# A change to a kernel

A Trainium2 kernel in Tile for eight cores. Each change is traced through the code before it is run; then its result is given, and at the end why.

## The inputs

From the reference program:

~~~python
D_MODEL = 1024
BATCH = 1
SEQ = 1024
DEPTH = 1
A_WIDTH = D_MODEL // 2
A_HEAD = 64
A_HEADS = A_WIDTH // A_HEAD
A_DECAY_RANK = 64
A_ICLR_RANK = 64
A_GATE_RANK = 128
GN_EPS = 64e-5
B_WIDTH = D_MODEL // 2
B_BLOCKS = 8
B_BLOCK = B_WIDTH // B_BLOCKS
CONV_WIDTH = 4
LRU_C = 8.0
IN_COLS = 3 * A_WIDTH + 2 * B_WIDTH + 2 * D_MODEL
N_GROUPS = 4
EXPERTS_PER_GROUP = 8
N_EXPERTS = N_GROUPS * EXPERTS_PER_GROUP
TOP_K = 2
D_EXPERT = 256
EPS = 1e-6
kernel_name = 'hybrid_rwkv7_rglru_hmoe_adaln'
~~~

The reference program's inputs, by name, type and shape, before any split over the cores:

~~~text
x: bfloat16 [1, 1024, 1024]
c: bfloat16 [1, 1024]
w_ada: bfloat16 [1, 1024, 6144]
b_ada: bfloat16 [1, 6144]
g_mix: bfloat16 [1, 1024]
w_in: bfloat16 [1, 1024, 4608]
mu_rkv: bfloat16 [1, 1536]
mu_wag: bfloat16 [1, 3, 1024]
w0: bfloat16 [1, 512]
w1: bfloat16 [1, 1024, 64]
w2: bfloat16 [1, 64, 512]
a0: bfloat16 [1, 512]
a1: bfloat16 [1, 1024, 64]
a2: bfloat16 [1, 64, 512]
g1: bfloat16 [1, 1024, 128]
g2: bfloat16 [1, 128, 512]
k_k: bfloat16 [1, 512]
k_a: bfloat16 [1, 512]
r_k: bfloat16 [1, 8, 64]
lnx_g: bfloat16 [1, 512]
lnx_b: bfloat16 [1, 512]
conv_w: bfloat16 [1, 4, 1, 512]
conv_b: bfloat16 [1, 512]
w_rgate: bfloat16 [1, 8, 64, 64]
b_rgate: bfloat16 [1, 512]
w_igate: bfloat16 [1, 8, 64, 64]
b_igate: bfloat16 [1, 512]
lam: bfloat16 [1, 512]
p_a: bfloat16 [1, 512, 1024]
p_b: bfloat16 [1, 512, 1024]
w_out: bfloat16 [1, 1024, 1024]
g_ffn: bfloat16 [1, 1024]
w_rg: bfloat16 [1, 1024, 4]
b_rg: bfloat16 [1, 4]
w_re: bfloat16 [1, 1024, 32]
b_re: bfloat16 [1, 32]
w1e: bfloat16 [1, 32, 1024, 256]
w3e: bfloat16 [1, 32, 1024, 256]
w2e: bfloat16 [1, 32, 256, 1024]
g_final: bfloat16 [1024]
w_ada_f: bfloat16 [1024, 2048]
b_ada_f: bfloat16 [2048]
~~~

## The kernel

This version passes the check below. Parts that the changes do not touch are left out, as marked.

~~~python
import math
from concourse import mybir
import concourse.bass as bass
from concourse.libnrt import PhysicalAddress
from concourse.replica_groups import get_dma_mask_from_physical, logical_to_physical_core_id
from concourse.kernels.custom_comms.mesh import tile_mesh_alltoall_device, tile_mesh_allgather_device
A = mybir.AluOpType
F = mybir.ActivationFunctionType
BF = mybir.dt.bfloat16
F32 = mybir.dt.float32
I32 = mybir.dt.int32
U32 = mybir.dt.uint32
ALLC = ("core_a", "core_b", "hbm")
G8 = [list(range(8))]
CW = 0.5 * math.exp(-0.5)
OFFS = {'Aak': 20512,
 'Arb': 166944,
 'Ark': 168992,
 'Bt': 177184,
 'FT': 171040,
 'Gs': 140288,
 'H8': 88576,
 'Kt': 179232,
 'Lh': 32768,
 'M': 129024,
 'N': 148480,
 'No32': 162848,
 'No64': 164896,
 'Nt': 160800,
 'Pa': 195616,
 'Pb': 160800,
 'Pi': 61536,
 'Pm': 150528,
 'Psi': 146432,
 'Q0': 193568,
 'Q1': 197664,
 'Q2': 171040,
 'Qt0': 195616,
 'Qt1': 199712,
 'Qt2': 146432,
 'R': 146432,
 'Ro': 30816,
 'Sc': 28736,
 'St': 81920,
 'T1': 171040,
 'T1t': 173088,
 'T2': 201760,
 'T3': 160800,
 'T4': 173088,
 'T5': 148480,
 'T5t': 197664,
 'T6t': 162848,
 'Tt2': 148480,
 'Tt3': 129024,
 'Tt4': 193568,
 'Vt': 175136,
 'W': 86528,
 'X': 142336,
 'Y': 152608,
 'Y0': 158752,
 'ar': 138240,
 'av': 131072,
 'b16': 81504,
 'b1hl': 127136,
 'b2row': 36864,
 'b32': 142336,
 'bb': 28736,
 'bias': 211104,
 'blk': 208032,
 'bon': 129024,
 'bq': 146432,
 'brf': 210336,
 'brt': 25216,
 'bt0': 62304,
 'bt1': 62816,
 'bt_': 53344,
 'btmp': 28992,
 'bu0': 62560,
 'bu1': 63072,
 'c4': 44032,
 'ca': 37216,
 'cen': 133632,
 'chl': 181280,
 'csum': 38912,
 'cur': 45088,
 'cv': 210752,
 'cwa': 43008,
 'cws': 50240,
 'cwt': 44288,
 'cwv': 44160,
 'cx': 31808,
 'dg': 114688,
 'dl': 20544,
 'eg': 36864,
 'eid': 38912,
 'eidi': 50304,
 'eps': 211072,
 'ev': 16384,
 'fo0': 38912,
 'fo1': 39936,
 'fs': 102400,
 'fsq': 30720,
 'g1row': 126976,
 'g2row': 32768,
 'g2s': 143744,
 'gat': 154656,
 'gb': 152608,
 'gbn': 138240,
 'gbs': 33184,
 'gc': 36960,
 'ge': 36864,
 'gf': 33152,
 'gg': 131072,
 'gl': 156704,
 'gq': 32896,
 'h2b': 40960,
 'h2t': 32768,
 'hb': 203808,
 'heT0': 49152,
 'heT1': 49664,
 'hhl': 134144,
 'hin': 211200,
 'ho': 16416,
 'id2': 209376,
 'idb': 208864,
 'idf': 207520,
 'idx': 50176,
 'io11': 210944,
 'io128': 133120,
 'io20': 210848,
 'j128': 210496,
 'jofs': 211168,
 'k2': 156704,
 'kf': 18464,
 'kkn': 22592,
 'kt_': 18464,
 'la': 26688,
 'lane': 35968,
 'lg': 53344,
 'lm': 44032,
 'lnb': 160800,
 'lnk': 20544,
 'lp': 30784,
 'lt': 40960,
 'lv': 86016,
 'lw': 18464,
 'lwF': 61536,
 'm01': 140288,
 'm018': 210624,
 'm1g': 63328,
 'm1s': 61792,
 'm1t': 36896,
 'm2g': 210144,
 'm2s': 65536,
 'm2t': 4096,
 'm4': 44288,
 'mNb': 142592,
 'mT32': 143104,
 'mT64': 143360,
 'mTR': 80480,
 'mTb': 142848,
 'mg': 81920,
 'mhalf': 81888,
 'mhl': 90112,
 'minc': 81248,
 'mix': 122880,
 'mk': 138240,
 'mlow': 61792,
 'mod1': 127008,
 'mod2': 140288,
 'mt': 133632,
 'mup': 62048,
 'nid': 79968,
 'oh': 32768,
 'onesb': 209632,
 'onesf': 207008,
 'pab': 32768,
 'rbias': 131072,
 'rcv': 0,
 'rkk': 160800,
 'rs0': 127168,
 'rstd': 127200,
 'rt': 44416,
 'rv': 34816,
 's1': 127104,
 's2row': 38912,
 'sc_': 32768,
 'sdat': 35712,
 'sfrow': 36864,
 'sge': 32896,
 'sh01': 131072,
 'sh10': 83968,
 'shrow': 34816,
 'slot': 33024,
 'sq2': 98304,
 'sqd': 134144,
 'sqk': 22592,
 'sqs': 122912,
 'ss': 127072,
 'ssum': 35712,
 'sv': 2048,
 't8': 44480,
 'ta': 24640,
 'tg': 114688,
 'th0': 47104,
 'th1': 48128,
 'th_c': 37184,
 'thr': 211136,
 'ti': 129024,
 'tile_f': 36000,
 'tl': 27712,
 'tmq0': 24640,
 'tmq1': 20544,
 'tmq2': 22560,
 'toh': 35520,
 'tr': 0,
 'ustr': 209888,
 'v1a': 61536,
 'v1b': 209120,
 'v1t': 208544,
 'v1u': 88064,
 'v2': 81760,
 'v2d': 28736,
 'vals': 35904,
 'vc': 36896,
 'vct': 37152,
 'vid': 211008,
 'w13': 0,
 'w2a': 65536,
 'w2s': 143616,
 'wa1': 32800,
 'wa2': 32800,
 'wgc0': 81920,
 'wgc1': 90112,
 'wgc2': 98304,
 'wgc3': 106496,
 'whi': 74848,
 'win': 69728,
 'wl': 118816,
 'wlo': 129024,
 'wout': 49152,
 'wrf': 205856,
 'wrg': 80992,
 'wrs': 138240,
 'wrt': 24640,
 'x1T': 32768,
 'x1t': 94208,
 'xT': 0,
 'x_sb': 16416,
 'xc': 24640,
 'xc2': 26688,
 'xch': 16416,
 'xg0': 181280,
 'xg1': 183328,
 'xg2': 185376,
 'xg3': 187424,
 'xg4': 189472,
 'xgT0': 38912,
 'xgT1': 40960,
 'xm0': 24640,
 'xm1': 114688,
 'xm2': 118784,
 'xo': 28736,
 'xown': 191520,
 'ya': 88064,
 'yb': 162848,
 'yc': 81920,
 'yrv': 122880,
 'ysd': 142336,
 'ysq': 164896,
 'yt0': 43008,
 'yt1': 45056,
 'zer': 158752}
def input_shard_spec():
    c1 = (None, ALLC)
    return {
        "w0": c1, "a0": c1, "k_k": c1, "k_a": c1, "r_k": (None, ALLC, None), "lnx_g": c1, "lnx_b": c1,
        "conv_w": (None, None, None, ALLC), "conv_b": c1, "b_rgate": c1, "b_igate": c1, "lam": c1,
        "w2": (None, None, ALLC), "a2": (None, None, ALLC), "g2": (None, None, ALLC),
        "w_rgate": (None, ALLC, None, None), "w_igate": (None, ALLC, None, None),
    }
def kernel(tc, ins, outs):
    nc = tc.nc
    V, S, PE, PL, SY = nc.vector, nc.scalar, nc.tensor, nc.gpsimd, nc.sync
    pid = nc.partition_id()
    ins = {k: v[:] for k, v in ins.items()}
    outs = [o[:] for o in outs]
    with tc.sbuf_pool(name="sb", bufs=1) as sb, tc.psum_pool(name="ps", bufs=8) as pp:
        def T(name, shape, dt=F32):
            return sb.tile(shape, dt, name=name, tag=name, offset=OFFS[name])
        ps_n = [0]
        def PS(dt=F32):
            ps_n[0] += 1
            return pp.tile([128, 512 if dt == F32 else 1024], dt, name="ps%d" % ps_n[0], tag="ps")
        H = [slice(0, 64), slice(64, 128)]
        mm = PE.matmul
        with tc.manual_schedule():
            row = lambda ap: ap.flatten().rearrange("(r c) -> r c", c=128)
            off = {}
            def vec_tile(name, src, eng):
                o = 0
                t = T(name, [sum(k for _, k in src), 128], BF)
                for n, k in src:
                    off[n] = (name, o)
                    eng.dma_start(out=t[o:o + k, :], in_=row(ins[n]))
                    o += k
                return t
            vc = vec_tile("vc", [("c", 8)], SY)
            wa1 = T("wa1", [128, 8, 256], BF)
            wada = ins["w_ada"][0].rearrange("(k p) c -> p k c", p=128)
            S.dma_start(out=wa1[:], in_=wada[:, :, bass.ds(pid * 256, 256)])
            x_sb = T("x_sb", [128, 8, 1024], BF)
            def xload(i):
                SY.dma_start(out=x_sb[:, 2 * i:2 * i + 2, :], in_=ins["x"][0, i * 256:(i + 1) * 256, :].rearrange("(a p) d -> p a d", p=128))
            xload(0)
            v1a = vec_tile("v1a", [("g_mix", 8), ("b_ada", 48), ("mu_wag", 24)], SY)
            xload(1)
            m1s = T("m1s", [128, 2])
            wv = ins["w_in"][0].rearrange("(k p) c -> p k c", p=128)
            win = T("win", [128, 8, 5, 64], BF)
            wl = T("wl", [128, 8, 256], BF)
            def late_loads():
                gate = nc.dram_tensor("gate_m1", [128, 2], F32)
                SY.dma_start(out=gate[:], in_=m1s[:])
                for q in (0, 1):
                    SY.dma_start(out=win[:, :, q, :], in_=wv[:, :, bass.ds(pid * 64 + 512 * q, 64)])
                xload(2)
                xload(3)
                for n, lo, hi in (("w1", 0, 64), ("a1", 64, 128), ("g1", 128, 256)):
                    SY.dma_start(out=wl[:, :, lo:hi], in_=ins[n][0].rearrange("(k p) c -> p k c", p=128))
                for q in (3, 2, 4):
                    SY.dma_start(out=win[:, :, q, :], in_=wv[:, :, bass.ds(pid * 64 + 512 * q, 64)])
# ... lines 333 to 346 left out
            V.memset(xT[:, :, 0:1], 0.0)
            cur = T("cur", [128, 4, 516])
            V.memset(cur[0:64, :, 0:4], 0.0)
            idb = T("idb", [128, 128], BF)
            V.tensor_copy(idb[:], idf[:])
# ... lines 352 to 358 left out
            VCA = lambda n, lo, hi: (v1t if off[n][0] == "v1a" else v1u)[:, off[n][1] + lo:off[n][1] + hi]
            VC = lambda n, j=0: VCA(n, 8 * j, 8 * j + 8)
# ... lines 361 to 366 left out
            V.tensor_copy(chl[:, :, 0], ca[:])
            V.tensor_tensor(chl[:, :, 1], ca[:], chl[:, :, 0], A.subtract)
            def xtrans(i):
                pt = PS(BF)
                for k in range(8):
                    PE.transpose(pt[:, k * 128:(k + 1) * 128], x_sb[:, i, k * 128:(k + 1) * 128], idb[:])
                V.tensor_copy(xT[:, :, 1 + i * 128:1 + (i + 1) * 128], pt[:].rearrange("p (k c) -> p k c", k=8))
# ... lines 374 to 376 left out
            def xsq(i, eng):
                if eng is S:
                    S.activation(sqs[:], x_sb[:, i, :], F.Square, accum_out=ss[:, i:i + 1])
                else:
                    V.scalar_tensor_tensor(sqd[:], x_sb[:, i, :], 1.0, x_sb[:, i, :], A.mult, A.mult, accum_out=ss[:, i:i + 1])
# ... lines 382 to 402 left out
            for i, n in enumerate(v2n):
                c2[n] = i
                SY.dma_start(out=v2[i:i + 1, :], in_=ins[n].flatten().rearrange("(r c) -> r c", c=64))
            c2["conv"] = 11
            SY.dma_start(out=v2[11:15, :], in_=ins["conv_w"][0, :, 0, :])
            c2["mu"] = 15
# ... lines 409 to 468 left out
            V.scalar_tensor_tensor(mT32[:], mup[:], -1.0, b32f, A.mult, A.mult)
            V.scalar_tensor_tensor(mT64[:], mup[:], -1.0, mT32[:], A.mult, A.subtract)
            V.tensor_tensor(mT32[:], mT32[:], mTb[:], A.subtract)
            V.tensor_scalar(mTR[:, 0, :], mup[:], -1.0, None, A.mult)
            V.tensor_copy(mTR[:, 1, :], minc[:])
# ... lines 474 to 479 left out
            V.tensor_copy(b1hl[:, :, 0], b1)
            V.tensor_tensor(b1hl[:, :, 1], b1, b1hl[:, :, 0], A.subtract)
            whi = T("whi", [128, 8, 320], BF)
            wlo = T("wlo", [128, 8, 320], BF)
            def wscale(k, lo, hi):
                wk = win[:, k, lo:hi, :].rearrange("p q c -> p (q c)")
                S.activation(whi[:, k, lo * 64:hi * 64], wk, F.Copy, scale=s1[:, k:k + 1])
                V.scalar_tensor_tensor(wlo[:, k, lo * 64:hi * 64], wk, s1[:, k:k + 1], whi[:, k, lo * 64:hi * 64], A.mult, A.subtract)
            for k in range(4):
                wscale(k, 0, 2)
            for i in range(4, 8):
                xtrans(i)
                wscale(i, 0, 2)
            gb = T("gb", [128, 512])
            def project_units(q):
                pq = PS()
                n = 0
                for k in range(8):
                    for w in (whi, wlo):
                        for h in range(2):
                            mm(pq[H[h], :], w[:, k, q * 64:(q + 1) * 64], xT[:, k, 1 + h * 512:1 + (h + 1) * 512], start=n == 0, stop=n == 15)
                        n += 1
                    yield pq
            def adv(g, n):
                for _ in range(n):
                    p = next(g)
                return p
            def project(q):
                return adv(project_units(q), 8)
            def ev_mul(q, pq):
                V.tensor_tensor(cur[:, q, 4:516], pq[:], R[:], A.mult)
            def ev_bias(q):
                S.activation(cur[:, q, 4:516], cur[:, q, 4:516], F.Identity, bias=bias[:, q:q + 1])
            def ev_halo(q):
                V.tensor_copy(cur[64:128, q, 0:4], cur[0:64, q, 512:516])
            def evict(q, pq):
                ev_mul(q, pq)
                ev_bias(q)
                ev_halo(q)
# ... lines 519 to 545 left out
            R = T("R", [128, 512])
# ... lines 547 to 559 left out
            for kk in K2:
                V.tensor_tensor(ho[:, kk, 0], ho[:, kk, 0], mk[:, bass.ds(pid * 128, 1)].to_broadcast([128, 4]), A.mult)
                V.tensor_tensor(dl[:, kk, :], ho[:, kk, 0:128], ho[:, kk, 1:129], A.subtract)
            for j, kr in ((0, range(0, 4)), (0, range(4, 8)), (2, range(4, 8))):
                for k in kr:
# ... lines 565 to 577 left out
            def lora(kk):
                for j in (1, 0):
                    for k in range(kk.start, kk.stop):
                        mm(pL[H[j], 0:128], lwF[:, k, H[j]], xm[j][:, k, :], start=k == 0, stop=k == 7)
                for k in range(kk.start, kk.stop):
                    mm(pG_[:, 0:128], lwF[:, k, 128:256], xm[2][:, k, :], start=k == 0, stop=k == 7)
# ... lines 584 to 588 left out
            V.tensor_copy(bt[:], pb[:, 0:10])
            bias = T("bias", [128, 5])
            bv = bt[:].rearrange("p (a b) -> p a b", b=2)
            V.tensor_tensor(bias[:], bv[:, :, 0], bv[:, :, 1], A.add)
            pv2 = PS(BF)
            PE.transpose(pv2[:, 0:18], v2d[:], idb[0:18, 0:18])
            lora(K2[1])
            ev_mul(1, pq1)
            ev_bias(1)
            cv = T("cv", [128, 18])
            V.tensor_copy(cv[:], pv2[:, 0:18])
            CV = lambda n, j=0: cv[:, c2[n] + j:c2[n] + j + 1]
            cx = T("cx", [128, 16])
            V.tensor_scalar(cx[:, 0:3], cv[:, c2["mu"]:c2["mu"] + 3], -1.0, 1.0, A.mult, A.add)
            ev_mul(0, pq0)
            ev_bias(0)
            mix = T("mix", [128, 3, 512])
            rr_, kk_, vv_ = mix[:, 0, :], mix[:, 1, :], mix[:, 2, :]
            tmqs = {}
            def mix_a(q):
                tmqs[q] = T("tmq%d" % q, [128, 512])
                S.activation(tmqs[q][:], cur[:, q, 4:516], F.Copy, scale=cx[:, q:q + 1])
            def mix_b(q):
                V.scalar_tensor_tensor(mix[:, q, :], cur[:, q, 3:515], CV("mu", q), tmqs[q][:], A.mult, A.add)
            def mixq(q):
                mix_a(q)
                mix_b(q)
            la = T("la", [128, 2, 128])
            lp = T("lp", [128, 2, 2, 128], BF)
            S.activation(la[0:64, 0, :], pL[0:64, 0:128], F.Tanh)
            V.tensor_copy(la[64:128, 0, :], pL[64:128, 0:128])
            V.tensor_copy(lp[:, 0, 0], la[:, 0])
            V.tensor_tensor(lp[:, 1, 0], la[:, 0], lp[:, 0, 0], A.subtract)
            ev_halo(1)
            mix_a(1)
            S.activation(la[:, 1, :], pG_[:, 0:128], F.Tanh, scale=0.5)
            V.tensor_scalar(la[:, 1, :], la[:, 1, :], 0.5, 0.5, A.mult, A.add)
            V.tensor_copy(lp[:, 0, 1], la[:, 1])
            V.tensor_tensor(lp[:, 1, 1], la[:, 1], lp[:, 0, 1], A.subtract)
            lcc.remote_dma_broadcast_einops(lg[:], lp[:].rearrange("p a b c -> p (a b c)"), remote_sem=lcc.sems[0], repeat="R P F -> S P R F")
            lcc.wait_inc(lcc.sems[0], 16, acquire=[lg[:]])
            lctx.__exit__(None, None, None)
            lgv = lg[:].rearrange("p r (a b c) -> p r a b c", a=2, b=2)
            S.preload_act_table_set("natural_log_exp_and_others")
            mix_b(1)
            pq3u = project_units(3)
            adv(pq3u, 3)
            sqk = T("sqk", [128, 512])
            S.activation(sqk[:], kk_, F.Square, scale=CV("k_k"))
            pkk = PS()
            mm(pkk[:], blk[:], sqk[:], start=True, stop=True)
            pq3 = adv(pq3u, 5)
            V.tensor_scalar(cx[:, 3:5], cv[:, c2["w0"]:c2["w0"] + 2], 0.5, None, A.mult)
            V.tensor_scalar(cx[:, 5:6], CV("k_a"), 0.5, None, A.mult)
            V.tensor_scalar(cx[:, 6:7], CV("k_a"), -0.5, 1.0, A.mult, A.add)
            V.tensor_scalar(cx[:, 7:9], cv[:, c2["b_rgate"]:c2["b_rgate"] + 2], 0.5, None, A.mult)
            tl = T("tl", [128, 4])
            V.tensor_scalar(tl[:, 3:4], CV("lam"), -1.0, 0.0, A.mult, A.max)
            ev_halo(0)
            mix_a(0)
            S.activation(tl[:, 0:1], CV("lam"), F.Abs)
            S.activation(tl[:, 1:2], tl[:, 0:1], F.Exp, scale=-1.0)
            S.activation(tl[:, 2:3], tl[:, 1:2], F.Ln, bias=1.0)
            mix_b(0)
            lnk = T("lnk", [128, 512])
            S.activation(lnk[:], pkk[:], F.Ln, bias=eps[:, 0:1])
            S.activation(lnk[:], lnk[:], F.Exp, scale=-0.5)
            S.preload_act_table_set("exp_and_others")
            V.tensor_tensor(cx[:, 9:10], tl[:, 2:3], tl[:, 3:4], A.add)
            V.tensor_scalar(cx[:, 9:10], cx[:, 9:10], 4.0, None, A.mult)
            hhl = T("hhl", [128, 2, 8, 128], BF)
            V.tensor_copy(hhl[:, 0], ho[:, :, 1:129])
            V.tensor_tensor(hhl[:, 1], ho[:, :, 1:129], hhl[:, 0], A.subtract)
            kkn = T("kkn", [128, 512])
            V.scalar_tensor_tensor(kkn[:], kk_, CV("k_k"), lnk[:], A.mult, A.mult)
            pq2u = project_units(2)
            adv(pq2u, 4)
            evict(3, pq3)
            xc = T("xc", [128, 512])
            xc2 = T("xc2", [128, 512])
            V.tensor_scalar(xc[:], cur[:, 3, 4:516], CV("conv", 3), CV("conv_b"), A.mult, A.add)
            V.scalar_tensor_tensor(xc2[:], cur[:, 3, 3:515], CV("conv", 2), xc[:], A.mult, A.add)
            V.scalar_tensor_tensor(xc[:], cur[:, 3, 2:514], CV("conv", 1), xc2[:], A.mult, A.add)
            V.scalar_tensor_tensor(xc2[:], cur[:, 3, 1:513], CV("conv", 0), xc[:], A.mult, A.add)
            xch = T("xch", [128, 2, 512], BF)
            S.copy(xch[:, 0, :], xc2[:])
            tg = T("tg", [128, 16, 128])
            def gate_units():
                for b in range(4):
                    pgt = PS()
                    for j in range(4):
                        n = 0
                        for k in range(8):
                            for l in range(2):
                                mm(pgt[:, j * 128:(j + 1) * 128], wgc[b][:, k, j * 128:(j + 1) * 128], hhl[:, l, k, :], start=n == 0, stop=n == 15)
                                n += 1
                                if n % 4 == 0:
                                    gdone[b] = (pgt, b * 16 + j * 4 + n // 4)
                                    yield
            gdone = {}
            gu = gate_units()
            def fill(n):
                for _ in range(n):
                    next(gu, None)
            def gate_tanh(b):
                S.activation(tg[:, b * 4:b * 4 + 4, :].rearrange("p a t -> p (a t)"), gdone[b][0][:], F.Tanh, scale=0.5)
            pz, pa, pgg = PS(), PS(), PS()
            for h in range(2):
                for l in range(2):
                    rr = slice(h * 4, h * 4 + 4)
                    mm(pz[H[h], :], w2s[0:64, :], lgv[0:64, rr, l, 0, :], start=l == 0, stop=l == 1)
            for h in range(2):
                for l in range(2):
                    rr = slice(h * 4, h * 4 + 4)
                    mm(pa[H[h], :], w2s[64:128, :], lgv[64:128, rr, l, 0, :], start=l == 0, stop=l == 1)
                    mm(pgg[H[h], :], g2s[:], lgv[:, rr, l, 1, :], start=l == 0, stop=l == 1)
            pq2 = adv(pq2u, 4)
            pq4u = project_units(4)
            lw = T("lw", [128, 8, 64])
            fl = lambda t: t[:].rearrange("p c t -> p (c t)")
            S.activation(fl(lw), pz[:], F.Tanh, scale=0.5, bias=cx[:, 3:4])
            ta = T("ta", [128, 512])
            S.activation(ta[:], pa[:], F.Tanh, scale=0.5, bias=cx[:, 4:5])
            V.tensor_scalar(lw[:], lw[:], 1.0, None, A.add)
            Sc = T("Sc", [128, 8, 64])
            V.tensor_tensor_scan(fl(Sc), m01[:].rearrange("p c t -> p (c t)"), fl(lw), 0.0, A.mult, A.add)
            Pm = T("Pm", [128, 8, 65])
            V.memset(Pm[:, :, 0:1], 1.0)
            Pi = T("Pi", [128, 8, 64])
            S.activation(Pi[:], Sc[:], F.Exp, scale=CW)
            S.activation(Pm[:, :, 1:65], Sc[:], F.Exp, scale=-CW)
            gat = T("gat", [128, 512])
            S.copy(gat[:], pgg[:])
            c8 = lambda ap: ap.rearrange("p (c t) -> p c t", c=8)
            kf = T("kf", [128, 512])
            PL.tensor_scalar(kf[:], ta[:], cx[:, 5:6], cx[:, 6:7], A.mult, A.add)
            k2 = T("k2", [128, 512])
            PL.tensor_tensor(k2[:], kk_, kf[:], A.mult)
            bb = T("bb", [128, 512])
            V.scalar_tensor_tensor(bb[:], ta[:], 1.0, kkn[:], A.add, A.mult)
            bt_ = T("bt_", [128, 8, 64])
            V.scalar_tensor_tensor(bt_[:], c8(bb[:]), 0.5, Pi[:], A.mult, A.mult)
            ar = T("ar", [128, 8, 2, 64])
            V.tensor_tensor(ar[:, :, 0, :], c8(kkn[:]), Pm[:, :, 0:64], A.mult)
            V.tensor_tensor(ar[:, :, 1, :], c8(rr_), Pm[:, :, 1:65], A.mult)
            kt_ = T("kt_", [128, 8, 64])
            V.tensor_tensor(kt_[:], c8(k2[:]), Pi[:], A.mult)
            V.tensor_tensor(xch[:, 1, :], xc2[:], xch[:, 0, :], A.subtract)
            wrt = T("wrt", [128, 8, 36], BF)
            SY.dma_start(out=wrt[:, :, 0:4], in_=ins["w_rg"][0].rearrange("(k p) c -> p k c", p=128))
            SY.dma_start(out=wrt[:, :, 4:36], in_=ins["w_re"][0].rearrange("(k p) c -> p k c", p=128))
            brt = T("brt", [1, 36], BF)
            SY.dma_start(out=brt[:, 0:4], in_=ins["b_rg"])
            SY.dma_start(out=brt[:, 4:36], in_=ins["b_re"])
            hall = nc.dram_tensor("hall", [1024, 1024], BF)
            ybuf = nc.dram_tensor("ybuf", [1024, 1024], BF)
            zer = T("zer", [128, 1024], BF)
            def prod(width, lhs, rhs):
                nb = (8 * width) // 512
                ts = [PS() for _ in range(nb)]
                per = 512 // width
                for c in range(8):
                    for h in range(2):
                        mm(ts[c // per][H[h], (c % per) * width:(c % per + 1) * width], lhs(c, h), rhs(c, h), start=True, stop=True)
                return ts
            bt_l = lambda c, h: bt_[H[h], c, :]
            kt_l = lambda c, h: kt_[H[h], c, :]
            ar_l = lambda c, h: ar[H[h], c, :, :].rearrange("p a t -> p (a t)")
            a_l = lambda c, h: ar[H[h], c, 0, :]
            idh = lambda c, h: idf[H[h], H[h]]
            nidh = lambda c, h: nid[H[h], H[h]]
            m8 = lambda m: m[:].unsqueeze(1).to_broadcast([128, 8, 64])
            p8 = lambda p: p[:].rearrange("p (c t) -> p c t", c=8)
            sq = lambda t: (lambda c, h: t[H[h], c, :])
            pN = prod(64, a_l, bt_l)[0]
            N = T("N", [128, 8, 64])
            V.tensor_tensor(N[:], p8(pN), m8(mNb), A.mult)
            pTR = prod(128, bt_l, ar_l)
            Nt = T("Nt", [128, 8, 64])
            No32 = T("No32", [128, 8, 64])
            No64 = T("No64", [128, 8, 64])
            Arb = T("Arb", [128, 8, 64])
            Aak = T("Aak", [128, 8, 64])
            Ark = T("Ark", [128, 8, 64])
            m4 = lambda m: m[:].unsqueeze(1).to_broadcast([128, 4, 64])
            for b in range(2):
                p4 = pTR[b][:].rearrange("p (c a t) -> p c a t", c=4, a=2)
                V.tensor_tensor(Nt[:, b * 4:b * 4 + 4, :], p4[:, :, 0, :], m4(mTb), A.mult)
                V.tensor_tensor(No32[:, b * 4:b * 4 + 4, :], p4[:, :, 0, :], m4(mT32), A.mult)
                V.tensor_tensor(No64[:, b * 4:b * 4 + 4, :], p4[:, :, 0, :], m4(mT64), A.mult)
                V.tensor_tensor(Arb[:, b * 4:b * 4 + 4, :], p4[:, :, 1, :], m4(minc), A.mult)
            T1 = T("T1", [128, 8, 64])
            T1t = T("T1t", [128, 8, 64])
            V.tensor_tensor(T1[:], N[:], m8(id2), A.add)
            V.tensor_tensor(T1t[:], Nt[:], m8(id2), A.add)
            pKR = prod(128, kt_l, ar_l)
            mneg = mTR[:, 0, :]
            for b in range(2):
                p4 = pKR[b][:].rearrange("p (c a t) -> p c a t", c=4, a=2)
                V.tensor_tensor(Aak[:, b * 4:b * 4 + 4, :], p4[:, :, 0, :], mneg.unsqueeze(1).to_broadcast([128, 4, 64]), A.mult)
                V.tensor_tensor(Ark[:, b * 4:b * 4 + 4, :], p4[:, :, 1, :], m4(minc), A.mult)
            Vt = T("Vt", [128, 8, 64])
            Bt = T("Bt", [128, 8, 64])
            Kt = T("Kt", [128, 8, 64])
            X = T("X", [128, 8, 128])
            v8 = vv_.rearrange("p (c t) -> p c t", c=8)
            S.copy(Bt[:], p8(prod(64, bt_l, idh)[0]))
            S.copy(Kt[:], p8(prod(64, kt_l, idh)[0]))
            S.copy(X[:, :, 0:64], p8(prod(64, a_l, nidh)[0]))
            evict(2, pq2)
            mixq(2)
            pq4 = adv(pq4u, 8)
            V.tensor_tensor(gb[:], pq4[:], R[:], A.mult)
            fill(4)
            S.copy(Vt[:], p8(prod(64, lambda c, h: v8[H[h], c, :], idh)[0]))
            pg = [PS(), PS()]
            for j in range(2):
                for h in range(2):
                    for l in range(2):
                        mm(pg[j][H[h], :], wrg[H[h], j, :], xch[H[h], l, :], start=l == 0, stop=l == 1)
            pm2 = PS()
            for i in range(6):
                for k in range(8):
                    mm(pm2[:, 2 * i:2 * i + 2], wa2[:, k, i * 128:(i + 1) * 128], chl[:, k, :], start=k == 0, stop=k == 7)
            S.copy(X[:, :, 64:128], p8(prod(64, sq(Aak), sq(Vt))[0]))
            wrf = T("wrf", [128, 8, 36])
            PL.tensor_copy(wrf[:], wrt[:])
            brf = T("brf", [1, 36])
            PL.tensor_copy(brf[:], brt[:])
            PL.memset(zer[:], 0.0)
            SY.dma_start(out=ybuf[:].rearrange("(r p) d -> p r d", p=128), in_=zer[:].unsqueeze(1).to_broadcast([128, 8, 1024]))
            onesb = T("onesb", [128, 128], BF)
            PL.memset(onesb[:], 1.0)
            ustr = T("ustr", [128, 128], BF)
            PL.affine_select(ustr[:], onesb[:], [[1, 128]], A.is_gt, 0.0, base=0, channel_multiplier=-1)
            PL.tensor_tensor(ustr[:], ustr[:], onesb[:], A.subtract)
            thr = T("thr", [128, 7])
            PL.iota(thr[:], [[128, 7]], base=128, channel_multiplier=0, allow_small_or_imprecise_dtypes=True)
            io11 = T("io11", [128, 11])
            PL.iota(io11[:], [[128, 11]], base=1, channel_multiplier=0, allow_small_or_imprecise_dtypes=True)
            io128 = T("io128", [128, 128])
            PL.iota(io128[:], [[1, 128]], base=0, channel_multiplier=0, allow_small_or_imprecise_dtypes=True)
            io20 = T("io20", [128, 20])
            PL.iota(io20[:], [[1, 20]], base=0, channel_multiplier=0, allow_small_or_imprecise_dtypes=True)
            vid = T("vid", [128, 8, 2])
            PL.iota(vid[:, :, 0], [[0, 8]], base=0, channel_multiplier=1, allow_small_or_imprecise_dtypes=True)
            PL.iota(vid[:, :, 1], [[128, 8]], base=-4096, channel_multiplier=0, allow_small_or_imprecise_dtypes=True)
            j128 = T("j128", [128, 4, 8])
            PL.iota(j128[:], [[128, 4], [0, 8]], base=1, channel_multiplier=0, allow_small_or_imprecise_dtypes=True)
            jofs = T("jofs", [128, 4])
            PL.iota(jofs[:], [[128, 4]], base=-384, channel_multiplier=0, allow_small_or_imprecise_dtypes=True)
            m018 = T("m018", [128, 4, 8])
            PL.memset(m018[:], 1.0)
            PL.memset(m018[:, :, 0:1], 0.0)
            NX = 5
            xgs = [T("xg%d" % i, [128, 1024], BF) for i in range(NX)]
            for t in xgs:
                PL.memset(t[:], 0.0)
            cen = T("cen", [128, 128])
            V.scalar_tensor_tensor(cen[:], blk[:], -1.0 / 64, idf[:], A.mult, A.add)
            tr = T("tr", [128, 512])
            ti = T("ti", [128, 512])
            S.activation(tr[:], pg[0][:], F.Tanh, scale=0.5, bias=cx[:, 7:8])
            S.activation(ti[:], pg[1][:], F.Tanh, scale=0.5, bias=cx[:, 8:9])
            sv = T("sv", [128, 512])
            V.tensor_scalar(sv[:], tr[:], cx[:, 9:10], cx[:, 9:10], A.mult, A.add)
            V.scalar_tensor_tensor(ti[:], ti[:], 1.0, xc2[:], A.add, A.mult)
            tsv = tr
            S.activation(tsv[:], sv[:], F.Tanh)
            av = T("av", [128, 512])
            S.activation(av[:], sv[:], F.Exp, scale=-1.0)
            bq = T("bq", [128, 512])
            V.tensor_tensor(bq[:], av[:], av[:], A.mult)
            V.scalar_tensor_tensor(bq[:], bq[:], 1.0, tsv[:], A.add, A.mult)
            m2t = T("m2t", [128, 12])
            V.tensor_copy(m2t[:], pm2[:, 0:12])
            m2v = m2t[:].rearrange("p (a b) -> p a b", b=2)
            m2s = T("m2s", [128, 6])
            V.tensor_tensor(m2s[:], m2v[:, :, 0], m2v[:, :, 1], A.add)
            m2g = T("m2g", [128, 8, 6])
            tile_mesh_allgather_device(tc, m2g[:], m2s[:], "R P F -> S P R F", replica_groups=G8)
            fill(4)
            pab = T("pab", [128, 8, 1024], BF)
            SY.dma_start(out=pab[0:64, :, :], in_=ins["p_a"][0].rearrange("(r c) d -> c r d", c=64))
            SY.dma_start(out=pab[64:128, :, :], in_=ins["p_b"][0].rearrange("(r c) d -> c r d", c=64))
            wout = T("wout", [128, 8, 1024], BF)
            SY.dma_start(out=wout[:], in_=ins["w_out"][0].rearrange("(k p) c -> p k c", p=128))
            w13 = T("w13", [128, 4, 8, 512], BF)
            w2a = T("w2a", [128, 4, 2, 1024], BF)
            for j in range(4):
                SY.dma_start(out=w13[:, j, :, 0:256], in_=ins["w1e"][0][bass.ds(pid + 8 * j, 1)].rearrange("o (k p) f -> p (o k) f", p=128))
                SY.dma_start(out=w13[:, j, :, 256:512], in_=ins["w3e"][0][bass.ds(pid + 8 * j, 1)].rearrange("o (k p) f -> p (o k) f", p=128))
                SY.dma_start(out=w2a[:, j], in_=ins["w2e"][0][bass.ds(pid + 8 * j, 1)].rearrange("o (k p) f -> p (o k) f", p=128))
            xown = T("xown", [128, 1024], BF)
            SY.dma_start(out=xown[:], in_=ins["x"][0, bass.ds(pid * 128, 128), :])
            def tt(name):
                return T(name, [128, 8, 64])
            Q, Qt, Tc, Tt = N, Nt, T1, T1t
            for j in range(4):
                if j < 3:
                    Q2, Q2t = tt("Q%d" % j), tt("Qt%d" % j)
                    S.copy(Q2[:], p8(prod(64, sq(Qt), sq(Q))[0]))
                    S.copy(Q2t[:], p8(prod(64, sq(Q), sq(Qt))[0]))
                if j:
                    Tn, Ttn = tt("T%d" % (j + 1)), tt("Tt%d" % (j + 1))
                    V.tensor_tensor(Tn[:], p8(prod(64, sq(Qt), sq(Tc))[0]), Tc[:], A.add)
                    V.tensor_tensor(Ttn[:], p8(prod(64, sq(Q), sq(Tt))[0]), Tt[:], A.add)
                    Tc, Tt = Tn, Ttn
                if j == 1:
                    lnb = T("lnb", [128, 512])
                    S.preload_act_table_set("natural_log_exp_and_others")
                    S.activation(lnb[:], bq[:], F.Ln, bias=eps[:, 1:2])
                    S.activation(lnb[:], lnb[:], F.Exp, scale=0.5)
                    V.scalar_tensor_tensor(ti[:], ti[:], 0.5, lnb[:], A.mult, A.mult)
                    hb = T("hb", [128, 512])
                    V.tensor_tensor_scan(hb[0:64, :], av[0:64, :], ti[0:64, :], 0.0, A.mult, A.add)
                    hin = T("hin", [128, 1])
                    V.tensor_copy(hin[64:128, :], hb[0:64, 511:512])
                    V.tensor_tensor_scan(hb[64:128, :], av[64:128, :], ti[64:128, :], hin[64:128, :], A.mult, A.add)
                Q, Qt = Q2, Q2t
            Pa = tt("Pa")
            S.copy(Pa[:], p8(prod(64, sq(No32), sq(Tc))[0]))
            T5, T5t = tt("T5"), tt("T5t")
            fill(2)
            V.tensor_tensor(T5[:], p8(prod(64, sq(Tt), sq(Pa))[0]), Tc[:], A.add)
            V.tensor_tensor(T5t[:], p8(prod(64, sq(Pa), sq(Tt))[0]), Tt[:], A.add)
            Pb = tt("Pb")
            S.copy(Pb[:], p8(prod(64, sq(No64), sq(T5))[0]))
            fill(2)
            T6t = tt("T6t")
            V.tensor_tensor(T6t[:], p8(prod(64, sq(Pb), sq(T5t))[0]), T5t[:], A.add)
            def bcast(name, j0, dt):
                t = T(name, [128, 1024], dt)
                for b in range(2):
                    px = PS()
                    for j in range(4):
                        sel = idb[0:48, j0 + b * 4 + j:j0 + b * 4 + j + 1].to_broadcast([48, 128])
                        mm(px[:, j * 128:(j + 1) * 128], sel, mt[:, 0, :], start=True, stop=dt == BF)
                        if dt == F32:
                            mm(px[:, j * 128:(j + 1) * 128], sel, mt[:, 1, :], start=False, stop=True)
                    S.copy(t[:, b * 512:(b + 1) * 512], px[:])
                return t
            M = T("M", [128, 8, 128])
            fill(2)
            pM = prod(128, sq(T6t), sq(X))
            for b in range(2):
                (S.copy if b else V.tensor_copy)(M[:, b * 4:b * 4 + 4, :], pM[b][:].rearrange("p (c t) -> p c t", c=4))
            fill(2)
            m1_l = lambda c, h: M[H[h], c, 0:64]
            m2_l = lambda c, h: M[H[h], c, 64:128]
            FT = tt("FT")
            V.tensor_tensor(FT[:], p8(prod(64, m1_l, sq(Bt))[0]), m8(id2), A.add)
            def prod2(l1, r1, l2, r2):
                p = PS()
                for c in range(8):
                    for h in range(2):
                        o = p[H[h], c * 64:(c + 1) * 64]
                        mm(o, l1(c, h), r1(c, h), start=True, stop=False)
                        mm(o, l2(c, h), r2(c, h), start=False, stop=True)
                return p
            Psi = T("Psi", [128, 8, 128])
            PL.memset(Psi[:], 0.0)
            V.tensor_tensor(Psi[:, :, 64:128], p8(prod2(sq(Bt), m2_l, sq(Kt), sq(Vt))), Pm[:, :, 64:65].to_broadcast([128, 8, 64]), A.mult)
            rkk = T("rkk", [128, 512])
            V.scalar_tensor_tensor(rkk[:], rr_, CV("r_k"), k2[:], A.mult, A.mult)
            W = tt("W")
            V.tensor_tensor(W[:], p8(prod(64, m1_l, sq(Arb))[0]), ar[:, :, 1, :], A.add)
            Y0 = T("Y0", [128, 512])
            S.copy(Y0[:], prod2(m2_l, sq(Arb), sq(Vt), sq(Ark))[:])
            ysd = T("ysd", [128, 8, 2, 128], BF)
            def ysplit(src, dp, h, lo_eng):
                d = ysd[H[dp], h * 4:h * 4 + 4, :, :]
                s4 = src[H[h], :].rearrange("p (r t) -> p r t", r=4)
                S.copy(d[:, :, 0, :], s4)
                if h == dp:
                    V.tensor_tensor(d[:, :, 1, :], s4, d[:, :, 0, :], A.subtract)
                else:
                    f = T("sh%d%d" % (dp, h), [128, 512])
                    S.copy(f[H[dp], :], src[H[h], :])
                    V.tensor_tensor(d[:, :, 1, :], f[H[dp], :].rearrange("p (r t) -> p r t", r=4), d[:, :, 0, :], A.subtract)
            gl = T("gl", [128, 512])
            S.activation(gl[:], gb[:], F.Gelu_apprx_tanh, bias=bias[:, 4:5])
            gate_tanh(0)
            S.preload_act_table_set("natural_log_exp_and_others")
            St = T("St", [128, 9, 128])
            V.memset(St[:, 0, :], 0.0)
            V.tensor_copy(St[:, 0, 0:64], id2[:])
            pG = PS()
            pY = PS()
            bon = T("bon", [128, 512])
            gg = T("gg", [128, 512])
# ... lines 980 to 982 left out
            for c in range(8):
# ... lines 984 to 997 left out
                if c == 4:
                    V.tensor_scalar(gg[:], gat[:], CV("lnx_g"), None, A.mult)
                if c == 5:
                    V.scalar_tensor_tensor(gbn[:], bon[:], CV("lnx_b"), gat[:], A.add, A.mult)
                if c == 6:
                    V.tensor_copy(Gs[64:128, 0:448], pG[64:128, 0:448])
# ... lines 1004 to 1008 left out
            Y = T("Y", [128, 512])
# ... lines 1010 to 1032 left out
            V.tensor_copy(mt[:, 0, :], pmt[0:48, 0:128])
            V.tensor_tensor(mt[:, 1, :], pmt[0:48, 0:128], mt[:, 0, :], A.subtract)
            ysplit(yb, 1, 0, None)
            ysplit(yb, 1, 1, None)
# ... lines 1037 to 1066 left out
            for b in range(2):
# ... lines 1068 to 1080 left out
                V.tensor_tensor(mg[:, sl, :], mg[:, sl, :], mgb[:, sl, :], A.add)
                S.copy(mhl[:, 0, sl, :], mg[:, sl, :])
                V.tensor_tensor(mhl[:, 1, sl, :], mg[:, sl, :], mhl[:, 0, sl, :], A.subtract)
            x1t = T("x1t", [128, 1024])
            for b in range(2):
# ... lines 1086 to 1120 left out
            V.max(t8[:], lm[:])
            V.tensor_tensor(rt[:, 4:5], t8[:, 1:2], t8[:, 0:1], A.subtract)
            S.activation(rt[:, 5:6], rt[:, 4:5], F.Exp)
            b2row = bcast("b2row", 8, BF)
# ... lines 1125 to 1153 left out
            V.tensor_copy(vals[:, :, 2], csum[:])
            V.tensor_tensor(vals[:, :, 3], csum[:], vals[:, :, 2], A.subtract)
            sc_ = T("sc_", [128, 4, 8])
            V.tensor_tensor_scan(sc_[:].rearrange("p j r -> p (j r)"), m018[:].rearrange("p j r -> p (j r)"), pc[:, 32:64], 0.0, A.mult, A.add)
# ... lines 1158 to 1165 left out
            V.tensor_tensor_scan(gc[:, 1:5], onesf[:, 0:4], gf[:], 0.0, A.mult, A.add)
            gb = T("gbs", [128, 4])
            V.scalar_tensor_tensor(gb[:], gc[:, 0:4], 128.0, jofs[:], A.mult, A.subtract)
            sge = T("sge", [128, 4, 8])
            V.scalar_tensor_tensor(sge[:], slot[:], 128.0, gb[:].unsqueeze(2).to_broadcast([128, 4, 8]), A.is_ge, A.mult)
            V.tensor_tensor(slot[:], slot[:], j128[:], A.add)
            V.tensor_tensor(slot[:], slot[:], sge[:], A.add)
# ... lines 1173 to 1178 left out
            tile_f = T("tile_f", [128, 8])
            V.tensor_tensor(tile_f[:], ssum[:], lane[:], A.subtract)
            toh = T("toh", [128, 8, 11], BF)
            V.tensor_tensor(toh[:], tile_f[:].unsqueeze(2).to_broadcast([128, 8, 11]), io11[:].unsqueeze(1).to_broadcast([128, 8, 11]), A.is_equal)
# ... lines 1183 to 1207 left out
            def egather(i):
                PL.indirect_dma_start(xgs[i % NX][:], None, hall[:], bass.IndirectOffsetOnAxis(ap=idx[:, i:i + 1], axis=0), bounds_check=1023, oob_is_err=False)
            ew = {}
            scat = []
            def estage_t(i):
                sfx = "%d" % (i % 2)
                xg = xgs[i % NX]
                pt = PS(BF)
                for k in range(8):
                    PE.transpose(pt[:, k * 128:(k + 1) * 128], xg[:, k * 128:(k + 1) * 128], idb[:])
                xgT = T("xgT" + sfx, [128, 1024], BF)
                V.tensor_copy(xgT[:, 0:512], pt[:, 0:512])
                S.copy(xgT[:, 512:1024], pt[:, 512:1024])
                e = slice(i, i + 1) if i < 4 else bass.ds(PE.value_load(eidi[0:1, i - 4:i - 3], min_val=0, max_val=3), 1)
                ew[i] = (xgT, e)
# ... lines 1223 to 1261 left out
            def overflow(lo, hi):
                for i in range(lo, hi):
                    egather(i)
                estage_t(lo)
                for i in range(lo, hi):
                    if i + 1 < hi:
                        estage_t(i + 1)
                    estage_h(i)
                    estage_y(i)
# ... lines 1271 to 1297 left out
            def route(arm):
                r = arm.logical % 8
                ph = lambda q: logical_to_physical_core_id(arm.logical - r + q, arm.node_id_4)
                return r, ph
# ... lines 1302 to 1319 left out
~~~

## The check

Each version is built for the chip and then run in the instruction-level simulator with its race detector on. The run must end, and the outputs must be finite and agree with the reference within bounds. A version can fail by a data race, a semaphore race, a deadlock, NaN or inf, wrong values, a read of memory that it has not written, or a refusal by the build. The simulator fills memory that was never written with NaN and refuses most reads of bytes that still belong to an earlier tile. Tile gives a tile its slot at its first write; tiles of one tag take their slots in the order in which the code first writes them, while other ready work may be reordered; a deadlock over slots is found when the kernel is built.

## Change 1, to the kernel above

~~~diff
--- before.py
+++ after.py
@@ -13,7 +13,7 @@
 ALLC = ("core_a", "core_b", "hbm")
 G8 = [list(range(8))]
 CW = 0.5 * math.exp(-0.5)
-OFFS = {'Aak': 20512,
+OFFS = {'Aak': 18464,
  'Arb': 166944,
  'Ark': 168992,
  'Bt': 177184,
@@ -29,7 +29,7 @@
  'Nt': 160800,
  'Pa': 195616,
  'Pb': 160800,
- 'Pi': 61536,
+ 'Pi': 65632,
  'Pm': 150528,
  'Psi': 146432,
  'Q0': 193568,
@@ -40,7 +40,7 @@
  'Qt2': 146432,
  'R': 146432,
  'Ro': 30816,
- 'Sc': 28736,
+ 'Sc': 61536,
  'St': 81920,
  'T1': 171040,
  'T1t': 173088,
@@ -64,13 +64,13 @@
  'b1hl': 127136,
  'b2row': 36864,
  'b32': 142336,
- 'bb': 28736,
+ 'bb': 63584,
  'bias': 211104,
  'blk': 208032,
  'bon': 129024,
  'bq': 146432,
  'brf': 210336,
- 'brt': 25216,
+ 'brt': 31360,
  'bt0': 62304,
  'bt1': 62816,
  'bt_': 53344,
@@ -133,7 +133,7 @@
  'k2': 156704,
  'kf': 18464,
  'kkn': 22592,
- 'kt_': 18464,
+ 'kt_': 28736,
  'la': 26688,
  'lane': 35968,
  'lg': 53344,
@@ -200,7 +200,7 @@
  'ssum': 35712,
  'sv': 2048,
  't8': 44480,
- 'ta': 24640,
+ 'ta': 28736,
  'tg': 114688,
  'th0': 47104,
  'th1': 48128,
@@ -211,7 +211,7 @@
  'tl': 27712,
  'tmq0': 24640,
  'tmq1': 20544,
- 'tmq2': 22560,
+ 'tmq2': 20512,
  'toh': 35520,
  'tr': 0,
  'ustr': 209888,
@@ -242,7 +242,7 @@
  'wrf': 205856,
  'wrg': 80992,
  'wrs': 138240,
- 'wrt': 24640,
+ 'wrt': 30784,
  'x1T': 32768,
  'x1t': 94208,
  'xT': 0,
@@ -668,10 +668,7 @@
             xc2 = T("xc2", [128, 512])
             V.tensor_scalar(xc[:], cur[:, 3, 4:516], CV("conv", 3), CV("conv_b"), A.mult, A.add)
             V.scalar_tensor_tensor(xc2[:], cur[:, 3, 3:515], CV("conv", 2), xc[:], A.mult, A.add)
-            V.scalar_tensor_tensor(xc[:], cur[:, 3, 2:514], CV("conv", 1), xc2[:], A.mult, A.add)
-            V.scalar_tensor_tensor(xc2[:], cur[:, 3, 1:513], CV("conv", 0), xc[:], A.mult, A.add)
             xch = T("xch", [128, 2, 512], BF)
-            S.copy(xch[:, 0, :], xc2[:])
             tg = T("tg", [128, 16, 128])
             def gate_units():
                 for b in range(4):
@@ -712,6 +709,8 @@
             V.tensor_scalar(lw[:], lw[:], 1.0, None, A.add)
             Sc = T("Sc", [128, 8, 64])
             V.tensor_tensor_scan(fl(Sc), m01[:].rearrange("p c t -> p (c t)"), fl(lw), 0.0, A.mult, A.add)
+            bb = T("bb", [128, 512])
+            V.scalar_tensor_tensor(bb[:], ta[:], 1.0, kkn[:], A.add, A.mult)
             Pm = T("Pm", [128, 8, 65])
             V.memset(Pm[:, :, 0:1], 1.0)
             Pi = T("Pi", [128, 8, 64])
@@ -724,8 +723,6 @@
             PL.tensor_scalar(kf[:], ta[:], cx[:, 5:6], cx[:, 6:7], A.mult, A.add)
             k2 = T("k2", [128, 512])
             PL.tensor_tensor(k2[:], kk_, kf[:], A.mult)
-            bb = T("bb", [128, 512])
-            V.scalar_tensor_tensor(bb[:], ta[:], 1.0, kkn[:], A.add, A.mult)
             bt_ = T("bt_", [128, 8, 64])
             V.scalar_tensor_tensor(bt_[:], c8(bb[:]), 0.5, Pi[:], A.mult, A.mult)
             ar = T("ar", [128, 8, 2, 64])
@@ -733,7 +730,8 @@
             V.tensor_tensor(ar[:, :, 1, :], c8(rr_), Pm[:, :, 1:65], A.mult)
             kt_ = T("kt_", [128, 8, 64])
             V.tensor_tensor(kt_[:], c8(k2[:]), Pi[:], A.mult)
-            V.tensor_tensor(xch[:, 1, :], xc2[:], xch[:, 0, :], A.subtract)
+            V.scalar_tensor_tensor(xc[:], cur[:, 3, 2:514], CV("conv", 1), xc2[:], A.mult, A.add)
+            V.scalar_tensor_tensor(xc2[:], cur[:, 3, 1:513], CV("conv", 0), xc[:], A.mult, A.add)
             wrt = T("wrt", [128, 8, 36], BF)
             SY.dma_start(out=wrt[:, :, 0:4], in_=ins["w_rg"][0].rearrange("(k p) c -> p k c", p=128))
             SY.dma_start(out=wrt[:, :, 4:36], in_=ins["w_re"][0].rearrange("(k p) c -> p k c", p=128))
@@ -781,6 +779,8 @@
             T1t = T("T1t", [128, 8, 64])
             V.tensor_tensor(T1[:], N[:], m8(id2), A.add)
             V.tensor_tensor(T1t[:], Nt[:], m8(id2), A.add)
+            S.copy(xch[:, 0, :], xc2[:])
+            V.tensor_tensor(xch[:, 1, :], xc2[:], xch[:, 0, :], A.subtract)
             pKR = prod(128, kt_l, ar_l)
             mneg = mTR[:, 0, :]
             for b in range(2):
~~~

### Trace

1. Hunks in order.
 - OFFS, all `[128,512]` f32 (2048 B per partition) unless noted: `Aak` to [18464,20512); `Pi` to [65632,67680); `Sc` to [61536,63584); `bb` to [63584,65632); `kt_` and `ta` both to [28736,30784); `tmq2` to [20512,22560); `wrt` (8·36·2 = 576 B) to [30784,31360); `brt` (72 B) to [31360,31432).
 - Convolution taps 1 and 0 (`xc`, `xc2`) move from before the gates to after `kt_`.
 - `bb` moves up, to just after the `Sc` scan.
 - The `xch[:, 0]` copy and `xch[:, 1]` subtract move to after `T1t`.
 - No PSUM tag, semaphore or shape changes.

2. Is `Sc`/`bb`/`Pi` laid over something alive? The map has `lwF` at 61536, and `win` starts at 69728. `lwF` holds 8·256 elements, so it ends at 65632 (2-byte) or 69728 (4-byte); its allocation line is left out. Its printed readers are in `lora(kk)`, and `lora(K2[1])` is issued well before `Sc`. The other names in [61536,67680) are `v1a`, `m1s`, `mlow`, `mup`, `bt0`, `bu0`, `bt1`, `bu1`, `m1g`, `m2s` and `w2a`. The small early ones up to `m1g` (63328 + 64 = 63392) lie inside `lwF`, so `lwF` already replaces them. `lg` is 8 ranks · 512 · 2 B = 8192 at 53344 and ends at 61536, exactly where `Sc` begins. No live reader is hit.

3. What comes later onto those bytes? `m2s` [65536,65560) overlaps `bb`, whose only reader is `V.scalar_tensor_tensor(bt_[:], c8(bb[:]), ...)`, issued before `m2s` on the same engine, and the overlap gives Tile a dependency. `wout` [49152,65536) covers `Sc` and part of `bb`; `w2a` [65536,81920) covers `Pi`. `Sc` is last read by the two Exp activations, and `Pi` by `bt_` and `kt_`. All are before those DMAs in the code, so the new tiles wait for the old ones' releases.

4. Is `ta` on 28736 safe, and then `kt_` on the same bytes? Before it, among others: `v2d` (18 partitions, 256 B, to 28992), read by the `pv2` transpose, and `btmp` at 28992. The `v2d` read precedes; the 10 bias columns in `bt` are read by `bias` before `ev_mul(1, pq1)`. `xm0` at 24640 with 4096 B ends at 28736. `ta` readers are `kf` on PL and `bb` on V. `kt_` is written as `c8(k2[:])` times `Pi`; `k2` needs `kf` through `PL.tensor_tensor(k2[:], kk_, kf[:], A.mult)`. So `ta` is dead when `kt_` is written: for the `kf` read by data flow as well as by tile release, for the `bb` read by tile release.

5. Does moving `bb` up read anything early? Its inputs are `ta`, written by `S.activation(ta[:], pa[:], ...)`, and `kkn`, both earlier in the code. V waits on S for `ta`; S's next work that needs V is the `Pi` Exp, which needs `Sc`, issued before `bb`. No cycle.

6. Convolution order: is a partial value consumed? The state before the move is `xc` = tap 3 plus bias and `xc2` = plus tap 2. Then tap 1 writes `xc` from `xc2`, and tap 0 writes `xc2` from `xc`: the same sequence, later. Readers of the final `xc2` are the `xch` copy and subtract, and `ti`; all follow. Inputs `cur[:, 3, 2:514]` and `cur[:, 3, 1:513]`: `cur` is [45088,53344), `bt_` starts at 53344, and `evict(2, pq2)` touches row 2 and comes later. Row 3 is intact.

7. Do `xc` [24640,26688) and `xc2` [26688,28736) survive the longer gap? The old `ta` at 24640 would have destroyed `xc`; it is now at 28736. The old `wrt`/`brt` also sat on `xc`; they have moved. `la` at 26688 and `tl` at 27712 are read before `xc2` first appears (`cx[:, 9:10]` is computed above). `tmq0` at 24640 is consumed by `mix_b(0)`, earlier. Nothing writes these bytes until `w13` [0,32768), and `ti` reads `xc2` before that DMA in code order. Closed.

8. `xch` [16416,18464): first write is now `S.copy(xch[:, 0, :], xc2[:])` after `T1t`. Its predecessor `ho` (8·129·4 = 4128, to 20544) is last read by `hhl`. `lw` and `kf` start at 18464. The subtract follows the copy, reads half 0 through Tile's dependency, and both halves precede the `pg` matmuls. PSUM: on S the copy follows `gat`, which frees `pgg`; on V the subtract precedes the `Aak` evictions. The copy needs only `xc2`, already issued on V. No PSUM ring wait runs backwards.

9. `Aak` on [18464,20512): predecessors are `lw` (read by the scan) and `kf` (read by `k2`). `Aak` needs `pKR`, which needs `kt_`, which needs `k2`. `Aak` is read by `prod(64, sq(Aak), sq(Vt))`, after `mixq(2)`. Does `tmq2` collide? It is [20512,22560), adjacent but disjoint; had it met the old `Aak` at 20512 it would have destroyed it, but both moved together. `lnk` [20544,22592) was last read by `kkn`; `kkn` starts at 22592, past the new `tmq2`. Clean.

10. `wrt`/`brt` on `lp` [30784,31808): the sharpest question. `lp` is the source of `lcc.remote_dma_broadcast_einops(lg[:], lp[:]...)`. `lcc.wait_inc(lcc.sems[0], 16, acquire=[lg[:]])` shows arrival of the peers' data here, not that this core's sends have finished reading. The Trainium skill's DMA page says a DMA's completion semaphore is the only order an author has. Does anything hold the SY load back? `lp` is a Tile tile and the broadcast is an accessor of it; a tile over the same bytes waits for a release that depends on all accessors. Independently, `w13` [0,32768) on the same SY queue already covers all of `lp`, with no printed wait of its own on those sends; it is later, but no time gap counts as an order for the race detector. The new load therefore uses a dependency that the code already needs. The library body is not printed, so this stays the residual risk.

11. Upper side of `wrt`/`brt`: `brt` ends at 31432, `cx` starts at 31808. `kt_` ends at 30784, exactly where `wrt` begins. PL copies both into `wrf` and `brf` before `w13` is issued. Every column of `wrt` (0:4, 4:36) and `brt` is written by DMA before that. `Ro` and `fsq` share this area; their lines are left out, but `lp` already overlays `Ro`, and `w13` covers the start of `fsq`.

12. Operand legality: the moved instructions keep their engines and SBUF operands; `PL` gains no PSUM operand; starts are multiples of 4. There is no space growth.

13. Weighing: every moved range is disjoint from live tiles, and every moved read follows its writers. The riskiest new access is the `wrt` load over `lp`; it closes on Tile's release of `lp`, whose accessor is the `remote_dma_broadcast_einops` line, which the `w13` load over the same bytes also requires. Should that fail, a data race is the form. The forecast is a pass.

Verdict before the run: it passes the check (chance of passing: 90 in 100).

### Result

The version passed the check.

## Why change 1 passed

A near version deadlocked:

~~~text
concourse.bass_interp.DeadlockException: Deadlock detected!
Tile ta_825 (needed by I-826, InstActivation from kernel.py::708) is waiting for a slot of tag 'ta' (without tag= or offset=, a tile's tag is its name) of pool 'sb' (bufs=1); live tiles on the bytes of that tag's free slots: xc_786.
If tiles on the same bytes must be live at the same time, give one of them other bytes, for example with offset= or a larger ring window.
Core 0, ins I-831, InstTensorScalarPtr from kernel.py::713 deadlocked waiting for instruction I-826, InstActivation from kernel.py::708 to complete in instruction I-831
[cut]
~~~

From that version to this one:

~~~diff
--- before.py
+++ after.py
@@ -14,5 +14,5 @@
 G8 = [list(range(8))]
 CW = 0.5 * math.exp(-0.5)
-OFFS = {'Aak': 20512,
+OFFS = {'Aak': 18464,
  'Arb': 166944,
  'Ark': 168992,
@@ -30,5 +30,5 @@
  'Pa': 195616,
  'Pb': 160800,
- 'Pi': 61536,
+ 'Pi': 65632,
  'Pm': 150528,
  'Psi': 146432,
@@ -41,5 +41,5 @@
  'R': 146432,
  'Ro': 30816,
- 'Sc': 28736,
+ 'Sc': 61536,
  'St': 81920,
  'T1': 171040,
@@ -65,5 +65,5 @@
  'b2row': 36864,
  'b32': 142336,
- 'bb': 28736,
+ 'bb': 63584,
  'bias': 211104,
  'blk': 208032,
@@ -71,5 +71,5 @@
  'bq': 146432,
  'brf': 210336,
- 'brt': 25216,
+ 'brt': 31360,
  'bt0': 62304,
  'bt1': 62816,
@@ -134,5 +134,5 @@
  'kf': 18464,
  'kkn': 22592,
- 'kt_': 18464,
+ 'kt_': 28736,
  'la': 26688,
  'lane': 35968,
@@ -201,5 +201,5 @@
  'sv': 2048,
  't8': 44480,
- 'ta': 24640,
+ 'ta': 28736,
  'tg': 114688,
  'th0': 47104,
@@ -212,5 +212,5 @@
  'tmq0': 24640,
  'tmq1': 20544,
- 'tmq2': 22560,
+ 'tmq2': 20512,
  'toh': 35520,
  'tr': 0,
@@ -243,5 +243,5 @@
  'wrg': 80992,
  'wrs': 138240,
- 'wrt': 24640,
+ 'wrt': 30784,
  'x1T': 32768,
  'x1t': 94208,
@@ -798,4 +798,6 @@
             evict(2, pq2)
             mixq(2)
+            pq4 = adv(pq4u, 8)
+            V.tensor_tensor(gb[:], pq4[:], R[:], A.mult)
             fill(4)
             S.copy(Vt[:], p8(prod(64, lambda c, h: v8[H[h], c, :], idh)[0]))
@@ -893,8 +895,4 @@
                     V.tensor_tensor(Ttn[:], p8(prod(64, sq(Q), sq(Tt))[0]), Tt[:], A.add)
                     Tc, Tt = Tn, Ttn
-                if j < 2:
-                    pq4 = adv(pq4u, 4)
-                if j == 2:
-                    V.tensor_tensor(gb[:], pq4[:], R[:], A.mult)
                 if j == 1:
                     lnb = T("lnb", [128, 512])
~~~

`xc` is the place most easily broken. The change defers `V.scalar_tensor_tensor(xc2[:], cur[:, 3, 1:513], CV("conv", 0), xc[:], A.mult, A.add)` until after `kt_`, so `xc` [24640,26688) stays live while `ta` is written. `'ta': 28736` keeps them apart. `ta` then has [28736,30784), whose later owner `kt_` comes after `kf` and `bb`, the readers of `ta`.

The near version had `'ta': 24640`, exactly the bytes of `xc`. The convolution taps do not differ between the two versions, so they were already late there. Its message says `ta_825` (I-826) waits for bytes held by live `xc_786`, and that I-831, from line 713, where the line numbers of the change's hunks put the `bb` instruction, waits for I-826. On the vector queue the taps that release `xc` stand behind `bb`. So `ta` waits for `xc`'s last reader, that reader waits behind `bb`, and `bb` waits for `ta`.

The message states the rule: tiles on the same bytes that must be live together need other bytes. The code supplies the queue order. In the kernel before the change, `'ta': 24640` was safe because both taps preceded `ta`.

On a chip. No chip run of this version is shown, and a pass in the simulator leaves that open.

The trace in hindsight. The forecast was right. Step 7 decided it, finding `xc` live over the longer gap and `ta` moved off its bytes.

False: step 7, "would have destroyed `xc`": Tile makes the new tile wait, and the near run deadlocked.
False: step 9, "it would have destroyed it": `tmq2` on live `Aak` would likewise wait, for a reader behind `mixq(2)`; not run.

Step 13 ranks the `wrt` load over `lp` as the riskiest; the shown failure was `ta` over `xc`. Step 10's close rests on the unprinted broadcast body. The pass settles in the simulator that no race was found there. Steps 2 and 11 also meet left-out lines.

To carry over. When instructions are deferred in a Tile kernel with fixed offsets and manual schedule, list each tile whose last reader moved later and check that no tile first written in between shares its bytes. If one does and that reader sits behind its consumer on one queue, expect a slot deadlock rather than overwritten data.
